# A change to a kernel

A Trainium2 kernel in Tile. Each change is traced through the code before it is run; then its result is given, and at the end why.

## The inputs

From the reference program:

~~~python
D_MODEL = 1024
BATCH = 1
SEQ = 1024
DEPTH = 1
DEC_BATCH = 8
DEC_SEQ = 4
PAST_LEN = 1024
PAGE_SIZE = 128
CHUNK = 128
A_GROUPS = 4
A_GROUP_DIM = 128
A_WIDTH = A_GROUPS * A_GROUP_DIM
HEAD_DIM = 64
KV_HEADS = 4
DIL_PAIRS = ((128, 1), (512, 4), (2048, 16))
N_DIL = len(DIL_PAIRS)
Q_HEADS = N_DIL * KV_HEADS
Q_W = Q_HEADS * HEAD_DIM
KV_W = KV_HEADS * HEAD_DIM
BAND = 128
MAX_WINDOW = 2048
C_WIDTH = 512
CONV_W = 3
D_FF = -(-(8 * D_MODEL) // (3 * 256)) * 256
EPS = 1e-6
SPLIT_SIZES = (A_WIDTH, A_WIDTH, Q_W, KV_W, KV_W, C_WIDTH, C_WIDTH, C_WIDTH, D_MODEL, D_MODEL, D_MODEL)
SPLIT_IDX = tuple(sum(SPLIT_SIZES[:i + 1]) for i in range(len(SPLIT_SIZES) - 1))
IN_W = sum(SPLIT_SIZES)
kernel_name = 'hybrid_gated_gmlp_dilated_conv_decoder_step'
_drawn_inputs = setup_inputs
def setup_inputs(seed: int = 0) -> dict:
    key = jax.random.key(seed)
    ks = jax.random.split(key, 24)
    f32 = jnp.float32
    def nrm(i, shape, scale):
        return jax.random.normal(ks[i], shape, f32) * scale
    win = min(MAX_WINDOW, PAST_LEN)
    return {
        'x_prompt': nrm(0, (BATCH, SEQ, D_MODEL), 1.0),
        'x_sample': nrm(1, (DEC_BATCH, DEC_SEQ, D_MODEL), 1.0),
        'cache_k_win': nrm(2, (DEPTH, DEC_BATCH, win, KV_HEADS, HEAD_DIM), 1.0),
        'cache_v_win': nrm(3, (DEPTH, DEC_BATCH, win, KV_HEADS, HEAD_DIM), 1.0),
        'state_conv': nrm(4, (DEPTH, DEC_BATCH, CONV_W - 1, C_WIDTH), 1.0),
        'g_pre_mix': 1.0 + nrm(5, (DEPTH, D_MODEL), 0.02),
        'g_post_mix': 1.0 + nrm(6, (DEPTH, D_MODEL), 0.02),
        'g_pre_ffn': 1.0 + nrm(7, (DEPTH, D_MODEL), 0.02),
        'g_post_ffn': 1.0 + nrm(8, (DEPTH, D_MODEL), 0.02),
        'w_in': nrm(9, (DEPTH, D_MODEL, IN_W), D_MODEL ** -0.5),
        'a_ln_g': 1.0 + nrm(10, (DEPTH, A_WIDTH), 0.02),
        'a_ln_b': nrm(11, (DEPTH, A_WIDTH), 0.02),
        'a_ws': nrm(12, (DEPTH, A_GROUPS, CHUNK, CHUNK), CHUNK ** -0.5),
        'a_bs': 1.0 + nrm(13, (DEPTH, A_GROUPS, CHUNK), 0.02),
        'c_conv_w': nrm(14, (DEPTH, CONV_W, C_WIDTH), CONV_W ** -0.5),
        'c_conv_b': nrm(15, (DEPTH, C_WIDTH), 0.02),
        'w_br_a': nrm(16, (DEPTH, A_WIDTH, D_MODEL), A_WIDTH ** -0.5),
        'w_br_b': nrm(17, (DEPTH, KV_W, D_MODEL), KV_W ** -0.5),
        'w_br_c': nrm(18, (DEPTH, C_WIDTH, D_MODEL), C_WIDTH ** -0.5),
        'b_gate': nrm(19, (DEPTH, 3 * D_MODEL), 0.02),
        'w_o': nrm(20, (DEPTH, D_MODEL, D_MODEL), D_MODEL ** -0.5),
        'w_ff_gate': nrm(21, (DEPTH, D_MODEL, D_FF), D_MODEL ** -0.5),
        'w_ff_up': nrm(22, (DEPTH, D_MODEL, D_FF), D_MODEL ** -0.5),
        'w_ff_down': nrm(23, (DEPTH, D_FF, D_MODEL), D_FF ** -0.5),
    }
def setup_inputs(seed=0):
    import zlib
    import numpy as np
    out = dict(_drawn_inputs(seed))
    spreads = {}
    factors = {'g_post_mix': 3.324,
     'g_pre_ffn': 3.443,
     'g_post_ffn': 56.138,
     'a_ln_g': 19.941,
     'a_ln_b': 20.26,
     'a_bs': 6.192,
     'c_conv_b': 4.378,
     'b_gate': 8.0}
    for name, (base, spread) in spreads.items():
        noise = np.random.default_rng([zlib.crc32(name.encode()), seed]).standard_normal(out[name].shape)
        drawn = base * np.exp(spread * noise) if base else spread * noise
        out[name] = jnp.asarray(drawn.astype(out[name].dtype))
    for name, factor in factors.items():
        out[name] = (out[name] * factor).astype(out[name].dtype)
    return out
~~~

## The kernel

This version passes the check below. Parts that the changes do not touch are left out, as marked.

~~~python
from contextlib import ExitStack, nullcontext
from itertools import chain
import concourse.bass as bass
import concourse.tile as tile
from concourse import mybir
from concourse._compat import with_exitstack
F32 = mybir.dt.float32
F32R = mybir.dt.float32r
AF = mybir.ActivationFunctionType
ALU = mybir.AluOpType
AX = mybir.AxisListType
P = 128
D = 1024
KD = D // P
TP = 1024
TS = 32
T = TP + TS
NB = 3
BW = T // NB
PB = (BW, BW, TP - 2 * BW)
LB = (slice(0, 384), slice(384, 768), slice(768, T))
LW = 384
QW = T // 4
QP = 288
H = 64
NKV = 4
AW = 512
# ... lines 28 to 31 left out
NEG = -1.0e30
REFETCH = 4
NKS = 672
SLOPES = [[2.0 ** (-8.0 * (g * NKV + h + 1) / 12.0) * DIL[g] for h in range(NKV)] for g in range(3)]
U_K, U_UA, U_Q, U_C, U_G = 0, 2, 6, 12, 24
U_BA, U_BC, U_BB = 48, 52, 56
U_O, U_FF = 58, 66
N_UNITS = U_FF + 3 * NF
# ... lines 40 to 51 stand in the diff
@with_exitstack
def tile_decoder_step(ctx: ExitStack, tc: tile.TileContext, i, o):
    nc = tc.nc
    SB, PS = bass.MemoryType.SB, bass.MemoryType.PSUM
    cp = ctx.enter_context(tc.tile_pool(name="cp", bufs=1))
    up = ctx.enter_context(tc.tile_pool(name="up", bufs=32))
    wp = ctx.enter_context(tc.tile_pool(name="wp", bufs=3))
# ... lines 59 to 65 stand in the diff
        serial[0] += 1
        return f"{s}_{serial[0]}"
    def U(dt=F32, w=T):
        return up.tile([P, w], dt, tag="U", name=nm("U"))
    def V(dt=F32):
        return vp.tile([P, T], dt, tag="V", name=nm("V"))
    banks = {"mm": 2, "s": 4, "t": 1, "o": 1}
    turn = [0]
    def psum(tag=None):
        if tag is None:
            turn[0] += 1
            tag = ("mm", "s", "s")[turn[0] % 3]
        return pp.tile([P, 512], F32, tag=tag, name=nm(tag), bufs=banks[tag])
    def norm_bank():
        return psum("t")
    def const(name, shape, src=None, dt=F32):
        t = cp.tile(shape, dt, tag=name, name=name)
        if src is not None:
            fill(t, src)
        return t
    def small(shape, tag, bufs=2, dt=F32):
        return sp.tile(shape, dt, tag=tag, name=nm(tag), bufs=bufs)
    def tmp(tag="ta"):
        return small([P, 2 * QW], tag, 3)
# ... lines 90 to 92 left out
    def split(x, hi, lo, eng=None):
        nc.scalar.copy(hi, x)
        (eng or nc.vector).tensor_tensor(out=lo, in0=x, in1=hi.bitcast(F32), op=ALU.subtract)
    as_written = [False]
# ... lines 97 to 99 left out
    def mm3(out, w, x, start, stop, onto=False):
        matmul(out, w[0], x[0], start=start, stop=False, skip_group_check=onto)
        matmul(out, w[0], x[1], start=False, stop=False, skip_group_check=onto)
        matmul(out, w[1], x[0], start=False, stop=stop, skip_group_check=onto)
    order = _unit_order()
    ready, fetched, pace = [], [0], [None]
    def load(n):
        raw = wp.tile([P, 1024], F32, tag="wr", name=nm("wr"), bufs=3)
        pace[0] = nc.sync.dma_start(out=raw, in_=i["w"][n])
        return raw
    def fill(out, in_):
        with tc.issue_after(pace[0].ins):
            nc.sync.dma_start(out=out, in_=in_)
    def fetch(n, spare=False, raw=None):
        raw = raw or load(n)
        if spare:
            kept = U_O <= n < U_O + REFETCH + 2
            hi, lo = (V(F32R) if kept else U(F32R))[:, :1024], (V(F32R) if n == U_O + REFETCH else U(F32R))[:, :1024]
        else:
            hi = wp.tile([P, 1024], F32R, tag="wh", name=nm("wh"), bufs=3)
            lo = wp.tile([P, 1024], F32R, tag="wl", name=nm("wl"), bufs=3)
        split(raw, hi, lo, nc.gpsimd if U_O <= n < U_O + KD and not spare else None)
        return hi, lo
    def ahead(n):
        while len(ready) < n and fetched[0] < len(order):
            m, spare = order[fetched[0]]
            ready.append((m, fetch(m, spare)))
            fetched[0] += 1
    def unit(n, more=1):
        ahead(1 + more)
        m, halves = ready.pop(0)
        assert m == n, (m, n)
        return halves
    def bs(b):
        return slice(b * BW, (b + 1) * BW)
# ... lines 135 to 142 left out
        ps = norm_bank()
# ... lines 144 to 159 left out
    G_PM, G_QM, G_PF, G_QF, V_BG, V_CW, V_CB = 0, 8, 16, 24, 32, 56, 68
    def vec(off):
        return vecs[:, off : off + 1]
    h_hi = [U(F32R) for _ in range(KD)]
    h_lo = [U(F32R) for _ in range(KD)]
    def load_blk(src, parts=1, ts=None):
        ts = ts or [U() for _ in range(3)]
# ... lines 167 to 174 left out
    def blk(ts, k):
        return ts[k // 3][:, (k % 3) * BW : (k % 3 + 1) * BW]
    def first_sums(xt):
        sums = []
        for q in range(2):
            ssum = small([P, LW], "ssum", 3)[:, :BW]
            for k in range(4 * q, 4 * q + 4):
                sq = ssum if k % 4 == 0 else tmp()[:, :BW]
                nc.scalar.activation(sq, blk(xt, k), AF.Square)
                if k % 4:
                    nc.vector.tensor_add(ssum, ssum, sq)
            sums.append(ssum)
        return sums
    def proj(w, b, ps):
        for k in range(KD):
            c = slice(k * P, (k + 1) * P)
            mm3(
                ps[:, :BW],
                (w[0][:, c], w[1][:, c]),
                (h_hi[k][:, bs(b)], h_lo[k][:, bs(b)]),
# ... lines 195 to 202 stand in the diff
    after = [last.ins]
# ... lines 204 to 212 stand in the diff
            nc.vector.scalar_tensor_tensor(
                out=lo, in0=x, scalar=vec(G_PM + k), in1=hi.bitcast(F32), op0=ALU.mult, op1=ALU.subtract
# ... lines 215 to 220 stand in the diff
    for k in range(KD):
        if k % 4 == 0:
            cs = slice(k * P, (k + 4) * P)
            nc.sync.dma_start(out=raw[0][:, cs], in_=i["w"][U_K][:, cs])
        nc.sync.dma_start(out=blk(xts[0], k), in_=i["xT"][0][:, k, :])
    raw += [load(U_K + 1), load(U_UA)]
    w4 = [[wp.tile([P, 1024], F32R, tag=t, name=nm(t), bufs=3) for t in ("wh", "wl")]]
# ... lines 228 to 234 stand in the diff
    for b in (1, 2):
        load_blk(i["xT"][b], KD, xts[b])
    for b in range(NB):
# ... lines 238 to 253 stand in the diff
    def wv_half(c):
        wv = []
        for k2 in range(KD // 2):
            raw = wp.tile([P, 1024], F32, tag="wr", name=nm("wr"), bufs=3)
            nc.sync.dma_start(out=raw[:, : 2 * HV], in_=i["wv"][c, k2])
            hi, lo = U(F32R), U(F32R)
            split(raw[:, : 2 * HV], hi[:, : 2 * HV], lo[:, : 2 * HV])
            for q in range(2):
                wv.append((hi[:, q * HV : (q + 1) * HV], lo[:, q * HV : (q + 1) * HV]))
        return wv
    hs = wp.tile([P, 1024], F32R, tag="wh", name=nm("wh"), bufs=3)
    nc.vector.memset(hs.bitcast(F32), 0.0)
    for k in range(KD):
        nc.vector.tensor_copy(hs[:, k * P + 32 : k * P + 64], h_hi[k][:, TP:].bitcast(F32))
        nc.vector.tensor_copy(hs[:, k * P + 64 : k * P + 96], h_lo[k][:, TP:].bitcast(F32))
    kS = const("kS", [P, 2, TS])
    for f in range(2):
        nc.vector.tensor_copy(kS[:, f], kT[f][:, TP:])
    v_dram = dp.tile([TP, 256], F32, tag="v_dram", name="v_dram")
    v_smp = const("v_smp", [TS, 256])
    gv = [U(F32, 1024) for _ in range(5)]
    def gvt(n):
        return gv[n // 2][:, (n % 2) * AW : (n % 2 + 1) * AW]
    mv = const("mv", [P, 9, 2])
    nc.vector.memset(mv, 1.0)
    def va_stats(n, rows):
        st = small([P, 6], "bst")
# ... lines 281 to 296 stand in the diff
        if c:
            v_nat += [U(F32, 1024), U(F32, 1024)]
        for n in range(8):
            tk = slice(n * P, (n + 1) * P)
            ps = psum()
            for k in range(KD):
                nc.tensor.matmul(ps[:, :HV], h_hi[k][:, tk], wv[k][0], start=k == 0, stop=False)
# ... lines 304 to 315 stand in the diff
            if n != 3:
                continue
            ps = psum()
            for k in range(KD):
                nc.tensor.matmul(ps[:96, :HV], hs[:, k * P + 32 : k * P + 128], wv[k][0], start=k == 0, stop=False)
                nc.tensor.matmul(ps[:96, :HV], hs[:, k * P : k * P + 96], wv[k][1], start=False, stop=k == KD - 1)
            lowp = tmp()[:TS, :HV]
            nc.scalar.copy(lowp, ps[32:64, :HV])
            sm = tmp()[:TS, :HV]
            nc.vector.tensor_add(sm, ps[:TS, :HV], lowp)
            lowp2 = tmp()[:TS, :HV]
# ... lines 327 to 336 stand in the diff
    bsb = wsT[:, AW : 2 * AW]
    with tc.issue_after(mark.ins):
        nc.scalar.dma_start(out=ln_g[:, :AW], in_=i["ln"][0:1, :].partition_broadcast(P))
        nc.scalar.dma_start(out=ln_g[:, AW : 2 * AW], in_=i["ln"][1:2, :].partition_broadcast(P))
        nc.scalar.dma_start(out=bsb, in_=i["ln"][2:3, :].partition_broadcast(P))
        nc.scalar.dma_start(out=wsT[:, :AW], in_=i["wsT"])
    wsS = const("wsS", [TS, 4 * TS], i["wsS"])
    nc.gpsimd.affine_select(
        out=wsT[:, :AW],
        in_=wsT[:, :AW],
        pattern=[[0, 4], [1, P]],
        compare_op=ALU.is_ge,
        fill=0.0,
# ... lines 350 to 352 left out
    nc.gpsimd.affine_select(
        out=wsS,
        in_=wsS,
        pattern=[[0, 4], [1, TS]],
        compare_op=ALU.is_ge,
        fill=0.0,
        base=0,
        channel_multiplier=-1,
    )
    for f in range(2, 4):
        w = unit(U_UA + f)
        u = U()
# ... lines 365 to 372 stand in the diff
    nc.vector.reciprocal(rs9, rs9)
    for n in range(9):
        r = P if n < 8 else TS
        x = gvt(n)[:r]
        nc.vector.tensor_scalar(
            out=x, in0=x, scalar1=mv[:r, n, 0:1], scalar2=rs9[:r, n : n + 1], op0=ALU.subtract, op1=ALU.mult
        )
        nc.vector.tensor_mul(x, x, ln_g[:r, :AW])
        nc.vector.tensor_add(x, x, ln_g[:r, AW : 2 * AW])
    nc.scalar.dma_start(out=o["av"], in_=gvt(8)[:TS])
    outs = dp.tile([10, P, T], F32, tag="outs", name="outs")
    for f in range(4):
        u = uT[f]
        fs = slice(f * P, (f + 1) * P)
        for half in range(2):
            ps = psum("s")
# ... lines 389 to 394 left out
            nc.vector.tensor_tensor(out=pv, in0=pv, in1=bb, op=ALU.add)
            uh = u[:, half * 512 : (half + 1) * 512]
            nc.vector.tensor_tensor(out=uh, in0=ps, in1=uh, op=ALU.mult)
        ps = psum("s")
        nc.tensor.matmul(
            ps[:, :TS], gvt(8)[:TS, fs], wsS[:, f * TS : (f + 1) * TS], start=True, stop=True
        )
        pv = ps[:, :TS].rearrange("p (b t) -> p b t", t=4)
        bb = bsb[:, f * P : f * P + 4].unsqueeze(1).to_broadcast([P, 8, 4])
        nc.vector.tensor_tensor(out=pv, in0=pv, in1=bb, op=ALU.add)
        nc.vector.tensor_tensor(out=u[:, TP:], in0=ps[:, :TS], in1=u[:, TP:], op=ALU.mult)
        nc.scalar.dma_start(out=outs[f], in_=u)
    qs = const("qs", [P, 2, 8, 32])
    nc.gpsimd.memset(qs, 0.0)
    st_dram = dp.tile([TP, 3, 8], F32, tag="st_dram", name="st_dram")
# ... lines 410 to 422 stand in the diff
        qT = U(F32, TP)
        for b in range(NB):
            ps = psum("mm")
            proj(w, b, ps)
            regroup(qT, ps, g, b)
            if b == 2:
# ... lines 429 to 441 stand in the diff
    for g in range(3):
        if g == 0:
            kg, vg = kT, v_nat
        else:
            kg = [U(F32, TP), U(F32, TP)]
            for f in range(2):
                d = DIL[g]
                nc.gpsimd.tensor_copy(
                    kg[f].rearrange("p (c a) -> p c a", c=d),
                    kT[f][:, :TP].rearrange("p (a c) -> p c a", c=d),
# ... lines 452 to 470 left out
        for hp in range(2):
# ... lines 472 to 475 left out
            bias = U()[:, :512].rearrange("p (h k) -> p h k", h=2)
# ... lines 477 to 498 left out
            for n in range(8):
# ... lines 500 to 502 left out
                k0 = (n - nk + 1) * P
                if n % 2 == 0:
                    pss = [psum("s"), psum("s")]
                pt = tmp()[:, :512].rearrange("p (h k) -> p h k", h=2)
                nmax = small([P, 2], "nmax", 4)
                for h in range(2):
                    hs_ = slice(h * 64, (h + 1) * 64)
# ... lines 510 to 517 left out
                    nc.vector.tensor_tensor_reduce(
# ... lines 519 to 521 left out
                        scale=1.0,
# ... lines 523 to 530 left out
                for h in range(2):
                    sc = pt[:, h, : nk * P]
                    nc.scalar.activation(
# ... lines 534 to 536 left out
                        bias=nmax[:, h : h + 1],
# ... lines 538 to 578 left out
        for _ in range(3):
# ... lines 580 to 632 left out
    def branch_in(o0, nk, raw=V):
        xs = []
        for k in range(nk):
            t = raw()
            fill(t, outs[o0 + k])
            hi, lo = U(F32R), U(F32R)
            split(t, hi, lo)
            xs.append((hi, lo))
        return xs
    def mix_groups():
# ... lines 643 to 659 left out
        for g in range(3):
            dst = den if g == 0 else dtmp
# ... lines 662 to 671 left out
        for half in range(2):
# ... lines 673 to 679 left out
        for hp in range(2):
            for g in range(3):
                for half in range(2):
# ... lines 683 to 692 left out
                    n0 = half * 512 // d
                    src = oT[g][hp].rearrange("p (c a) -> p a c", c=d)[:, n0 : n0 + 512 // d, :]
                    psv = ps.rearrange("p (a c) -> p a c", c=d)
                    dst = ob[hp][:, half * 512 : (half + 1) * 512]
# ... lines 697 to 706 left out
    def sample_sum():
# ... lines 708 to 726 left out
        for g in range(3):
            dst = dsum if g == 0 else dt2
# ... lines 729 to 732 left out
        for g in range(3):
            nc.vector.tensor_tensor(out=wv4[:, :, g, :], in0=wv4[:, :, g, :], in1=dsum, op=ALU.mult)
        yield
        tp = psum("t")
        nc.tensor.transpose(tp[:, :4], ws, ident[:4, :4])
        rS = small([P, 4], "rS", 1)
        nc.vector.tensor_copy(rS, tp[:, :4])
        for hp in range(2):
            yield
            ps = psum("t")
            for bg in range(2):
                se = hp * 2 + bg
                nc.vector.scalar_tensor_tensor(
                    out=oS[:, se, :], in0=oS[:, se, :], scalar=rS[:, se : se + 1], in1=hmask, op0=ALU.mult, op1=ALU.mult
                )
                nc.tensor.matmul(ps[:, bg * 16 : bg * 16 + 16], oS[:, se, :], selS, start=True, stop=True)
            obs = small([P, TS], "obs")
            nc.scalar.copy(obs, ps[:, :TS])
            nc.scalar.dma_start(out=outs[4 + hp][:, TP:], in_=obs)
# ... lines 752 to 758 stand in the diff
        nc.vector.tensor_copy(convo[:, f, 0:2], z[:, TP - 2 : TP])
        nc.vector.tensor_copy(convo[:, f, 2:18].rearrange("p (b t) -> p b t", t=2), zs[:, :, 4:6])
        yield
        y = V()
        cw = [vec(V_CW + 3 * f + t) for t in range(3)]
        cb_ = vec(V_CB + f)
        nc.vector.tensor_scalar(
            out=y[:, :TP], in0=z[:, :TP], scalar1=cw[2], scalar2=cb_, op0=ALU.mult, op1=ALU.add
        )
        ys = y[:, TP:].rearrange("p (b t) -> p b t", t=4)
        nc.vector.tensor_scalar(
            out=ys, in0=zs[:, :, 2:6], scalar1=cw[2], scalar2=cb_, op0=ALU.mult, op1=ALU.add
        )
        for s in (1, 2):
            nc.vector.scalar_tensor_tensor(
                out=y[:, s:TP], in0=z[:, : TP - s], scalar=cw[2 - s], in1=y[:, s:TP], op0=ALU.mult, op1=ALU.add
            )
            nc.vector.scalar_tensor_tensor(
                out=ys, in0=zs[:, :, 2 - s : 6 - s], scalar=cw[2 - s], in1=ys, op0=ALU.mult, op1=ALU.add
            )
            yield
        nc.vector.tensor_mul(y, y, yb)
        nc.scalar.dma_start(out=outs[6 + f], in_=y)
        if f == 3:
            nc.scalar.dma_start(out=o["conv"], in_=convo)
        yield
    attn = chain(mix_groups(), *(sample_set(se) for se in range(4)), sample_sum())
    taps = iter(())
# ... lines 787 to 792 stand in the diff
            w = unit(U_C + 3 * f + q)
# ... lines 794 to 822 stand in the diff
        nk = len(xs)
        for k in range(nk):
            c = ((j % (KD // nk)) * nk + k) * P
            mm3(
                ps, (w[0][:, c : c + P], w[1][:, c : c + P]), (xs[k][0][:, ts], xs[k][1][:, ts]),
                k == 0, k == nk - 1,
            )
        dst, s = mg[j][:, ts], sig[:, ts]
# ... lines 831 to 856 stand in the diff
    for q in range(4):
        merge(KD - 1, qs_(q), sig, wbr, xs)
        mx_hi.append([U(F32R), U(F32R)])
        mx_lo.append([U(F32R), U(F32R)])
        for j in range(KD):
            split(mg[j][:, qs_(q)], qblk(mx_hi[q], j), qblk(mx_lo[q], j))
    x1_dram = dp.tile([P, KD, T], F32, tag="x1_dram", name="x1_dram")
    mixes, held, squares = [None] * 4, [], [None]
    def wo_mm(q, f0, f1):
        if f0 == 0:
            mixes[q] = [U(), U()], [U(), U()], tmp("tb")
            first = qblk(mixes[q - 1][0] if q else mx_hi[0], 0)[:, :1].bitcast(F32)
            for t in (*mixes[q][0], *mixes[q][1]):
                nc.gpsimd.tensor_copy(t[:, :1], first)
            for c in range(2):
                nc.sync.dma_start(out=mixes[q][1][c], in_=i["xQ"][q, c])
        mix, _, ssum = mixes[q]
        for f in range(f0, f1):
            if q == 0 or f < REFETCH:
                w = unit(U_O + f)
                if f >= REFETCH:
                    held.append(w)
            else:
                w = held[f - REFETCH]
            ps = psum()[:, :QW]
            for k in range(KD):
                c = slice(k * P, (k + 1) * P)
                mm3(ps, (w[0][:, c], w[1][:, c]), (qblk(mx_hi[q], k), qblk(mx_lo[q], k)), k == 0, k == KD - 1)
            nc.scalar.activation(qblk(mix, f), ps, AF.Copy, scale=vec(G_QM + f))
            if f % 2 == 0:
                squares[0] = tmp() if f else ssum
            sq = squares[0]
            nc.scalar.activation(sq[:, f % 2 * QW : (f % 2 + 1) * QW], ps, AF.Square)
            if f % 2 and f > 1:
                nc.vector.tensor_add(ssum, ssum, sq)
    def folded(s):
        nc.vector.tensor_add(s[:, :QW], s[:, :QW], s[:, QW:])
        return s[:, :QP]
# ... lines 895 to 905 stand in the diff
        r = rstd(folded(ssum))
        s2 = None
        for c in range(2):
            by_token(mix[c], r)
            nc.vector.tensor_add(mix[c], mix[c], x[c])
            for h in range(2):
                sq = tmp() if s2 else tmp("tb")
                nc.scalar.activation(sq, mix[c][:, 2 * h * QW : 2 * (h + 1) * QW], AF.Square)
                if s2:
                    nc.vector.tensor_add(s2, s2, sq)
                else:
                    s2 = sq
            yield
        for c in range(2):
            nc.scalar.dma_start(
                out=x1_dram[:, 4 * c : 4 * c + 4, qs_(q)], in_=mix[c].rearrange("p (f t) -> p f t", f=4)
            )
        s2 = folded(s2)
        yield
        yield
        r = rstd(s2)
        for c in range(2):
            v = x[c].rearrange("p (f t) -> p f t", f=4)
            nc.vector.tensor_tensor(
                out=v, in0=mix[c].rearrange("p (f t) -> p f t", f=4),
                in1=r[:, :QW].unsqueeze(1).to_broadcast([P, 4, QW]), op=ALU.mult,
            )
            for f in range(4 * c, 4 * c + 4):
# ... lines 934 to 1044 stand in the diff
        todo = [wo_norm(q)]
    def as_is(f):
        r = raw_unit(U_FF + f)
        hi = V(F32R)[:, :1024] if f > 1 else ring("wh")
        lo = V(F32R)[:, :1024] if f == 3 else ring("wl")
        split(r, hi, lo)
        return hi, lo
    def quarter(w, q, a):
        for half in range(2):
# ... lines 1054 to 1069 stand in the diff
        firsts.append((w, a))
        for q in range(3):
            quarter(w, q, a)
# ... lines 1073 to 1080 stand in the diff
    for _ in todo[0]:
        pass
    a = U()
    gate_up(DIRECT, w, (0,), a)
# ... lines 1085 to 1095 stand in the diff
    acc = [U() for _ in range(KD)]
    mid.close()
    pd = ctx.enter_context(tc.tile_pool(name="pd", bufs=8, space=PS, reuse_waits="tile"))
    def bank():
        return pd.tile([P, 512], F32, tag="bank", name=nm("bank"), bufs=8)
    norm_bank = bank
    def down_in(f):
        t = U()
        nc.sync.dma_start(out=t, in_=a_dram[f])
        return t, raw_unit(U_FF + 3 * f + 2)
    def down_parts(t, r):
        a, w = (U(F32R), U(F32R)), (ring("wh"), ring("wl"))
        split(r, *w)
        split(t, *a)
        return a, w
    def ff_down(aa, ws, f, ts):
        c = slice(f * P, (f + 1) * P)
# ... lines 1113 to 1139 left out
    def finish(b, r, f0, f1):
        ts = LB[b]
# ... lines 1142 to 1149 left out
    for b, ts in enumerate(LB):
        w = ts.stop - ts.start
        before, sums = sums, [small([P, LW], "ssum", 3)[:, :w]]
# ... lines 1153 to 1176 left out
def _shape_constants(np):
# ... lines 1178 to 1181 left out
    bias = np.full((6, P, 2, 2 * P), NEG)
# ... lines 1183 to 1206 left out
    for hp in range(2):
        for bg in range(2):
            for j in range(4):
                for g in range(3):
                    for h in range(2):
                        for t in range(4):
# ... lines 1213 to 1215 left out
                            row = np.full(NKS, NEG)
# ... lines 1217 to 1316 left out
~~~

## The check

Each version is built for the chip and then run in the instruction-level simulator with its race detector on. The run must end, and the outputs must be finite and agree with the reference within bounds. A version can fail by a data race, a semaphore race, a deadlock, NaN or inf, wrong values, a read of memory that it has not written, or a refusal by the build. The simulator fills memory that was never written with NaN and refuses most reads of bytes that still belong to an earlier tile. Tile gives a tile its slot at its first write; tiles of one tag take their slots in the order in which the code first writes them, while other ready work may be reordered; a deadlock over slots is found when the kernel is built.

## Change 1, to the kernel above

~~~diff
--- before.py
+++ after.py
@@ -40,12 +40,7 @@
 def _unit_order():
     n = [(u, False) for u in range(U_G)]
     n[U_UA + 1] = (U_UA + 1, True)
-    for br, u0 in enumerate((U_BA, U_BC)):
-        for j in range(KD):
-            n.append((U_G + br * 8 + j, False))
-            if j % 2 == 0:
-                n.append((u0 + j // 2, False))
-    n += [(u, False) for u in (U_G + 16, U_BB, *range(U_G + 17, U_G + 21), U_BB + 1, *range(U_G + 21, U_G + 24))]
+    n += [(u, False) for u in (U_G, U_G + 1, *range(U_BA, U_O))]
     n += [(U_O + f, f >= REFETCH) for f in range(KD)]
     n += [(U_O + f, False) for f in range(REFETCH)] * 3
     return n
@@ -59,7 +54,8 @@
     sp = ctx.enter_context(tc.tile_pool(name="sp", bufs=2))
     front = ExitStack()
     vp = front.enter_context(tc.tile_pool(name="vp", bufs=3))
-    pp = front.enter_context(tc.tile_pool(name="pp", bufs=2, space=PS))
+    banked = ExitStack()
+    pp = banked.enter_context(tc.tile_pool(name="pp", bufs=2, space=PS))
     dp = ctx.enter_context(tc.tile_pool(name="dp", bufs=1, space=bass.MemoryType.DRAM))
     serial = [0]
     def nm(s):
@@ -195,8 +191,6 @@
                 k == 0,
                 k == KD - 1,
             )
-    def scaled(out, ps, b):
-        nc.vector.tensor_tensor(out=out, in0=ps[:, :BW], in1=rb[:, bs(b)], op=ALU.mult)
     kT = [V(), V()]
     uT = [U(), U()]
     rb = V()
@@ -204,9 +198,9 @@
     def then(f, *args):
         with tc.issue_after(after[0]):
             return f(*args)
-    def scale_in(b, xt, k0, k1):
+    def scale_in(xt, k0, k1):
         for k in range(k0, k1):
-            x, hi, lo = blk(xt, k), h_hi[k][:, bs(b)], h_lo[k][:, bs(b)]
+            x, hi, lo = blk(xt, k), h_hi[k][:, bs(0)], h_lo[k][:, bs(0)]
             with tc.issue_after(after[0]):
                 last = nc.scalar.activation(hi, x, AF.Copy, scale=vec(G_PM + k))
             after[0] = last.ins
@@ -215,6 +209,20 @@
             )
     def rows_norm(b, xt):
         rstd(*then(first_sums, xt), out=rb[:, bs(b)], soon=False)
+    h_dram = dp.tile([P, KD, T], F32, tag="h_dram", name="h_dram")
+    def normed(b, xt):
+        for k in range(KD):
+            x = blk(xt, k)
+            nc.vector.scalar_tensor_tensor(
+                out=x, in0=x, scalar=vec(G_PM + k), in1=rb[:, bs(b)], op0=ALU.mult, op1=ALU.mult
+            )
+            split(x, h_hi[k][:, bs(b)], h_lo[k][:, bs(b)])
+        for q in range(3):
+            n = min(3, KD - 3 * q)
+            nc.scalar.dma_start(
+                out=h_dram[:, 3 * q : 3 * q + n, bs(b)],
+                in_=xt[q][:, : n * BW].rearrange("p (f t) -> p f t", f=n),
+            )
     xts = [[U() for _ in range(3)] for _ in range(NB)]
     claim(*xts[1], *xts[2])
     raw = [wp.tile([P, 1024], F32, tag="wr", name=nm("wr"), bufs=3)]
@@ -228,7 +236,7 @@
     for k in range(0, KD, 4):
         cs = slice(k * P, (k + 4) * P)
         then(split, raw[0][:, cs], w4[0][0][:, cs], w4[0][1][:, cs])
-        scale_in(0, xts[0], k, k + 4)
+        scale_in(xts[0], k, k + 4)
     for q, (m, spare) in enumerate(order[1:4]):
         w4.append(then(fetch, m, spare, raw[q + 1] if q < 2 else None))
     fetched[0] = 4
@@ -238,16 +246,23 @@
         pss = [psum() for _ in range(4)]
         for f in range(2):
             proj(w4[f], b, pss[f])
-        rows_norm(b, xts[b])
+        if b == 0:
+            rows_norm(0, xts[0])
         if b < NB - 1:
-            scale_in(b + 1, xts[b + 1], 0, KD)
+            rows_norm(b + 1, xts[b + 1])
+            normed(b + 1, xts[b + 1])
         for f in range(2, 4):
             proj(w4[f], b, pss[f])
         for f in range(4):
-            dst = (kT[f] if f < 2 else uT[f - 2])[:, bs(b)]
-            scaled(dst, pss[f], b)
+            dst, ps = (kT[f] if f < 2 else uT[f - 2])[:, bs(b)], pss[f][:, :BW]
+            if b == 0:
+                nc.vector.tensor_tensor(out=dst, in0=ps, in1=rb[:, bs(0)], op=ALU.mult)
+                ps = dst
+            elif f < 2:
+                nc.vector.tensor_copy(dst, ps)
             if f >= 2:
-                nc.scalar.activation(dst, dst, AF.Gelu_apprx_tanh)
+                nc.scalar.activation(dst, ps, AF.Gelu_apprx_tanh)
+    normed(0, xts[0])
     for f in range(2):
         nc.scalar.dma_start(out=o["kT"][f * P : (f + 1) * P, :], in_=kT[f])
     HV = (AW + 256) // 2
@@ -281,16 +296,6 @@
         nc.vector.bn_stats(out=st[:rows], in_=gvt(n)[:rows])
         nc.vector.bn_aggr(out=mv[:rows, n, :], in_=st[:rows])
     ident = const("ident", [P, P], i["ident"])
-    rc = const("rc", [P, 9])
-    row = tmp()[:8, : 2 * P]
-    nc.scalar.dma_start(out=row[:, :P], in_=rb[:1, :TP].rearrange("o (n t) -> o n t", n=8))
-    ps = psum("t")
-    nc.tensor.transpose(ps[:, :8], row[:, :P], ident[:8, :8])
-    nc.tensor.transpose(ps[:TS, 8:9], rb[:1, TP:], ident[:1, :1])
-    nc.vector.tensor_copy(rc[:, :8], ps[:, :8])
-    nc.vector.tensor_copy(rc[:TS, 8:], ps[:TS, 8:9])
-    def rcol(n):
-        return rc[: min(P, T - n * P), n : n + 1]
     v_nat, mark = [], None
     for c in range(2):
         wv = wv_half(c)
@@ -304,12 +309,12 @@
                 nc.tensor.matmul(ps[:, :HV], h_hi[k][:, tk], wv[k][1], start=False, stop=False)
                 nc.tensor.matmul(ps[:, :HV], h_lo[k][:, tk], wv[k][0], start=False, stop=k == KD - 1)
             if c == 0:
-                nc.scalar.activation(gvt(n)[:, :HV], ps[:, :HV], AF.Gelu_apprx_tanh, scale=rcol(n))
+                nc.scalar.activation(gvt(n)[:, :HV], ps[:, :HV], AF.Gelu_apprx_tanh)
             else:
-                gelu = nc.scalar.activation(gvt(n)[:, HV:], ps[:, : AW - HV], AF.Gelu_apprx_tanh, scale=rcol(n))
+                gelu = nc.scalar.activation(gvt(n)[:, HV:], ps[:, : AW - HV], AF.Gelu_apprx_tanh)
                 mark = mark or gelu
                 vt = v_nat[n // 4][:, (n % 4) * 256 : (n % 4 + 1) * 256]
-                nc.vector.tensor_scalar(out=vt, in0=ps[:, AW - HV : HV], scalar1=rcol(n), scalar2=None, op0=ALU.mult)
+                nc.vector.tensor_copy(vt, ps[:, AW - HV : HV])
                 va_stats(n, P)
                 nc.scalar.dma_start(out=o["v"][tk, :], in_=vt)
                 nc.scalar.dma_start(out=v_dram[tk, :], in_=vt)
@@ -327,10 +332,10 @@
             nc.scalar.copy(lowp2, ps[64:96, :HV])
             nc.vector.tensor_add(sm, sm, lowp2)
             if c == 0:
-                nc.scalar.activation(gvt(8)[:TS, :HV], sm, AF.Gelu_apprx_tanh, scale=rcol(8))
+                nc.scalar.activation(gvt(8)[:TS, :HV], sm, AF.Gelu_apprx_tanh)
             else:
-                nc.scalar.activation(gvt(8)[:TS, HV:], sm[:, : AW - HV], AF.Gelu_apprx_tanh, scale=rcol(8))
-                nc.vector.tensor_scalar(out=v_smp, in0=sm[:, AW - HV :], scalar1=rcol(8), scalar2=None, op0=ALU.mult)
+                nc.scalar.activation(gvt(8)[:TS, HV:], sm[:, : AW - HV], AF.Gelu_apprx_tanh)
+                nc.vector.tensor_copy(v_smp, sm[:, AW - HV :])
     va_stats(8, TS)
     nc.scalar.dma_start(out=o["v"][TP:, :], in_=v_smp)
     ln_g, wsT = U(), U()
@@ -365,8 +370,7 @@
         for b in range(NB):
             ps = psum()
             proj(w, b, ps)
-            scaled(u[:, bs(b)], ps, b)
-            nc.scalar.activation(u[:, bs(b)], u[:, bs(b)], AF.Gelu_apprx_tanh)
+            nc.scalar.activation(u[:, bs(b)], ps[:, :BW], AF.Gelu_apprx_tanh)
         uT.append(u)
     rs9 = const("rs9", [P, 9])
     nc.scalar.activation(rs9, mv[:, :, 1], AF.Sqrt, bias=eps_t, scale=1.0)
@@ -410,13 +414,12 @@
     oT = [[None, None] for _ in range(3)]
     def regroup(dst, ps, g, b):
         d, n0, n = DIL[g], b * BW, PB[b]
-        nc.vector.scalar_tensor_tensor(
+        nc.vector.tensor_scalar(
             out=dst[:, :TP].rearrange("p (c a) -> p c a", c=d)[:, :, n0 // d : (n0 + n) // d],
             in0=ps[:, :n].rearrange("p (a c) -> p c a", c=d),
-            scalar=H ** -0.5,
-            in1=rb[:, n0 : n0 + n].rearrange("p (a c) -> p c a", c=d),
+            scalar1=H ** -0.5,
+            scalar2=None,
             op0=ALU.mult,
-            op1=ALU.mult,
         )
     def queries(g, hp):
         w = unit(U_Q + g * 2 + hp)
@@ -429,13 +432,12 @@
                 smp = ps[:, PB[2] : BW].rearrange("p (b t) -> p b t", t=4)
                 for h in range(2):
                     hs_ = slice(h * 64, (h + 1) * 64)
-                    nc.vector.scalar_tensor_tensor(
+                    nc.vector.tensor_scalar(
                         out=qs[hs_, hp, :, g * 8 + h * 4 : g * 8 + h * 4 + 4],
                         in0=smp[hs_],
-                        scalar=H ** -0.5,
-                        in1=rb[hs_, TP:].rearrange("p (b t) -> p b t", t=4),
+                        scalar1=H ** -0.5,
+                        scalar2=None,
                         op0=ALU.mult,
-                        op1=ALU.mult,
                     )
         return qT
     nextq = queries(0, 0)
@@ -752,7 +754,6 @@
     cst = const("cst", [P, 4, 8, 2], i["cst"])
     convo = const("convo", [P, 4, 18])
     def conv(f, z, yb):
-        nc.vector.tensor_mul(z, z, rb)
         zs = small([P, 8, 6], "zs")
         nc.vector.tensor_copy(zs[:, :, 0:2], cst[:, f])
         nc.vector.tensor_copy(zs[:, :, 2:6], z[:, TP:].rearrange("p (b t) -> p b t", t=4))
@@ -787,6 +788,118 @@
     def tick():
         next(taps, None)
         next(attn, None)
+    sets = [[None] * 8, [None] * 8]
+    def qs_(q):
+        return slice(q * QW, (q + 1) * QW)
+    def put(n, x, s):
+        hi, lo = U(F32R), U(F32R)
+        split(x, hi, lo)
+        sets[s][n] = [(hi[:, qs_(k)], lo[:, qs_(k)]) for k in range(4)]
+    def halves(s, b11, b21, b12, b22):
+        def sub(out, a, b):
+            nc.vector.tensor_tensor(out=out, in0=a, in1=b, op=ALU.subtract)
+        sub(b12, b12, b11)
+        sub(b22, b22, b12)
+        put(2, b22, s)
+        yield
+        sub(b11, b22, b11)
+        put(3, b11, s)
+        yield
+        put(4, b12, s)
+        yield
+        sub(b21, b21, b22)
+        put(5, b21, s)
+        yield
+    turns, wx = {"wr": 0, "wh": 0, "wl": 0}, None
+    def ring(tag, dt=F32R):
+        turns[tag] += wx is not None
+        if turns[tag] % 4 == 1:
+            return wx.tile([P, 1024], dt, tag=tag + "x", name=nm(tag), bufs=1)
+        return wp.tile([P, 1024], dt, tag=tag, name=nm(tag), bufs=3)
+    def pair():
+        return pf.tile([P, 1024], F32, tag="pair", name=nm("pair"), bufs=4)
+    def raw_unit(n):
+        t = ring("wr", F32)
+        pace[0] = nc.sync.dma_start(out=t, in_=i["w"][n])
+        return t
+    def halved(n0, n1, spare):
+        r0, r1 = raw_unit(n0), raw_unit(n1)
+        a, b = slice(0, 512), slice(512, 1024)
+        out = {}
+        def parts(n, x, tiles, c):
+            hi, lo = tiles[0][:, c], tiles[1][:, c]
+            split(x, hi, lo)
+            out[n] = hi, lo
+        def total(out, x, y, op):
+            nc.vector.tensor_tensor(out=out, in0=x, in1=y, op=op)
+        t = ring("wh"), ring("wl")
+        parts(0, r0[:, a], t, a)
+        s1 = tmp("tb")[:, :512]
+        total(s1, r1[:, a], r1[:, b], ALU.add)
+        total(r1[:, a], r0[:, a], r1[:, a], ALU.subtract)
+        total(r0[:, a], s1, r0[:, a], ALU.subtract)
+        parts(2, r0[:, a], t, b)
+        t = ring("wh"), ring("wl")
+        parts(1, r0[:, b], t, a)
+        parts(3, r1[:, a], t, b)
+        total(r0[:, b], r0[:, b], r0[:, a], ALU.subtract)
+        h1 = spare(F32R)
+        split(s1, h1[:, a], h1[:, b])
+        out[4] = h1[:, a], h1[:, b]
+        t = ring("wh"), ring("wl")
+        parts(5, r1[:, b], t, a)
+        parts(6, r0[:, b], t, b)
+        return out
+    def banks_for(ss):
+        return psum() if len(ss) == 1 else pair()
+    def product(ps, w, n, ss, start=True):
+        for e, s in enumerate(ss):
+            out = ps[:, e * 512 : e * 512 + QW]
+            for k in range(4):
+                c = slice(k * P, (k + 1) * P)
+                mm3(out, (w[n][0][:, c], w[n][1][:, c]), sets[s][n][k], start and k == 0, k == 3, onto=not start)
+    def by_set(x, ss):
+        return x.rearrange("p (s h t) -> p s h t", s=2, h=2)[:, ss[0] : ss[0] + len(ss)]
+    def seven(w, ss, c11, c22, c21, c12):
+        n = len(ss)
+        def view(ps):
+            return ps.rearrange("p (s t) -> p s t", s=n)[:, :, :QW]
+        def e(tag):
+            return tmp(tag).rearrange("p (s t) -> p s t", s=2)[:, :n]
+        def add(out, ps, y):
+            nc.vector.tensor_tensor(out=out, in0=view(ps), in1=y, op=ALU.add)
+        p1, u2, u3 = e("ta"), e("tb"), e("ta")
+        A, B = banks_for(ss), banks_for(ss)
+        product(A, w, 0, ss)
+        nc.scalar.copy(p1, view(A))
+        product(B, w, 2, ss)
+        add(u2, B, p1)
+        product(A, w, 1, ss, start=False)
+        c11(view(A))
+        C, E = banks_for(ss), banks_for(ss)
+        product(C, w, 3, ss)
+        add(u3, C, u2)
+        product(E, w, 4, ss)
+        t22 = c22(None)
+        t22 = e("tb") if t22 is None else t22
+        add(t22, E, u3)
+        c22(t22)
+        product(C, w, 5, ss, start=False)
+        c21(view(C), u2)
+        product(E, w, 6, ss, start=False)
+        c12(view(E), u2, t22)
+    def left(gen):
+        for _ in gen:
+            pass
+    def quarters(s):
+        ts = []
+        for q in (2 * s, 2 * s + 1):
+            for c in range(2):
+                t = U()
+                fill(t.rearrange("p (f t) -> p f t", f=4), h_dram[:, 4 * c : 4 * c + 4, qs_(q)])
+                ts.append(t)
+        return ts
+    others = iter(())
     for f in range(4):
         z, yb = U(), U()
         for q, dst in enumerate((z, yb)):
@@ -794,29 +907,75 @@
             for b in range(NB):
                 ps = psum("mm")
                 proj(w, b, ps)
-                scaled(dst[:, bs(b)], ps, b)
+                nc.scalar.copy(dst[:, bs(b)], ps[:, :BW])
                 tick()
-        if f == 3:
-            xs_a = branch_in(0, 4, U)
+                if f == 3:
+                    next(others, None)
         w = unit(U_C + 3 * f + 2)
         for b in range(NB):
             ps = psum("mm")
             proj(w, b, ps)
             nc.vector.tensor_tensor(out=z[:, bs(b)], in0=ps[:, :BW], in1=z[:, bs(b)], op=ALU.mult)
             tick()
+        left(taps)
         taps = conv(f, z, yb)
+        if f == 2:
+            left(attn)
+            others = halves(0, *quarters(0))
+    left(others)
+    sig_dram = dp.tile([24, P, T], F32, tag="sig_dram", name="sig_dram")
+    def bias_of(u):
+        return vec(V_BG + (u if u < 8 else u + 8 if u < 16 else u - 8))
+    def sigmoid(out, ps, u):
+        nc.scalar.activation(out, ps, AF.Sigmoid, bias=bias_of(u))
+    for s in range(2):
+        even, odd = qs_(2 * s), qs_(2 * s + 1)
+        sets[s][0] = [(h_hi[k][:, even], h_lo[k][:, even]) for k in range(4)]
+        sets[s][1] = [(h_hi[k][:, even], h_lo[k][:, even]) for k in range(4, KD)]
+        sets[s][6] = [(h_hi[k][:, odd], h_lo[k][:, odd]) for k in range(4, KD)]
+    as_written[0] = True
+    for u in range(2):
+        sig, w = V(), unit(U_G + u)
+        for b in range(NB):
+            ps = psum()
+            proj(w, b, ps)
+            sigmoid(sig[:, bs(b)], ps[:, :BW], u)
+            if u == 0 and b == 0:
+                left(taps)
+                others = halves(1, *quarters(1))
+            next(others, None)
+        nc.scalar.dma_start(out=sig_dram[u], in_=sig)
+    left(others)
+    banked.close()
+    mid = ExitStack()
+    pf = mid.enter_context(tc.tile_pool(name="pf0", bufs=4, space=PS, reuse_waits="tile"))
+    def gates(w, u, ss, a0, a1):
+        v0, v1 = by_set(a0, ss), by_set(a1, ss)
+        def add(out, ps, u2, u):
+            nc.vector.tensor_tensor(out=out, in0=ps, in1=u2, op=ALU.add)
+            sigmoid(out, out, u)
+        def c22(t):
+            if t is not None:
+                sigmoid(t, t, u + 1)
+            return v1[:, :, 1]
+        seven(
+            w, ss, lambda ps: sigmoid(v0[:, :, 0], ps, u), c22,
+            lambda ps, u2: add(v1[:, :, 0], ps, u2, u + 1),
+            lambda ps, u2, t: add(v0[:, :, 1], ps, u2, u),
+        )
+    for u in range(2, 24, 2):
+        w = halved(U_G + u, U_G + u + 1, V)
+        a0, a1 = V(), V()
+        gates(w, u, (0, 1), a0, a1)
+        nc.scalar.dma_start(out=sig_dram[u], in_=a0)
+        nc.scalar.dma_start(out=sig_dram[u + 1], in_=a1)
+    mid.close()
+    banked = ExitStack()
+    pp = banked.enter_context(tc.tile_pool(name="pp1", bufs=2, space=PS, reuse_waits="tile"))
     mg = []
-    def gate_block(w, sig, v, b):
-        ps = psum()
-        proj(w, b, ps)
-        s = sig[:, bs(b)]
-        scaled(s, ps, b)
-        nc.scalar.activation(s, s, AF.Sigmoid, bias=vec(V_BG + v))
-    def gate(u, v):
-        sig, w = V(), unit(u)
-        for b in range(NB):
-            gate_block(w, sig, v, b)
-            tick()
+    def gated(u):
+        sig = V()
+        fill(sig, sig_dram[u])
         return sig
     def merge(j, ts, sig, w, xs, first=False):
         ps = psum()[:, : ts.stop - ts.start]
@@ -831,26 +990,26 @@
         nc.vector.tensor_tensor(out=dst if first else s, in0=ps, in1=s, op=ALU.mult)
         if not first:
             nc.vector.tensor_add(dst, dst, s)
-    for br, (o0, u0, v0) in enumerate(((0, U_BA, 0), (6, U_BC, 16))):
-        xs = branch_in(o0, 4) if br else xs_a
+    xs = branch_in(0, 4, U)
+    for br, (o0, u0) in enumerate(((0, U_BA), (6, U_BC))):
+        if br:
+            xs = branch_in(o0, 4, U)
         for j in range(KD):
-            sig = gate(U_G + br * 8 + j, v0 + j)
+            sig = gated(br * 8 + j)
             if j % 2 == 0:
                 wbr = unit(u0 + j // 2)
             if br == 0:
                 mg.append(U())
             for b in range(NB):
                 merge(j, bs(b), sig, wbr, xs, br == 0)
-    xs = branch_in(4, 2)
+    xs = branch_in(4, 2, U)
     for j in range(KD):
-        sig = gate(U_G + 16 + j, 8 + j)
+        sig = gated(16 + j)
         if j % 4 == 0:
             wbr = unit(U_BB + j // 4)
         if j < KD - 1:
             for b in range(NB):
                 merge(j, bs(b), sig, wbr, xs)
-    def qs_(q):
-        return slice(q * QW, (q + 1) * QW)
     def qblk(ts, k):
         return ts[k // 4][:, (k % 4) * QW : (k % 4 + 1) * QW]
     mx_hi, mx_lo = [], []
@@ -895,11 +1054,6 @@
     def by_token(x, r):
         v = x.rearrange("p (f t) -> p f t", f=4)
         nc.vector.tensor_tensor(out=v, in0=v, in1=r[:, :QW].unsqueeze(1).to_broadcast([P, 4, QW]), op=ALU.mult)
-    sets = [[None] * 8, [None] * 8]
-    def put(n, x, s):
-        hi, lo = U(F32R), U(F32R)
-        split(x, hi, lo)
-        sets[s][n] = hi, lo
     def wo_norm(q):
         mix, x, ssum = mixes[q]
         yield
@@ -934,111 +1088,34 @@
                 nc.scalar.activation(qblk(x, f), qblk(x, f), AF.Copy, scale=vec(G_PF + f))
             put(((0, 1), (7, 6))[q % 2][c], x[c], q // 2)
             yield
-    def halves(s):
-        (b11, b21), (b12, b22) = mixes[2 * s][1], mixes[2 * s + 1][1]
-        def sub(out, a, b):
-            nc.vector.tensor_tensor(out=out, in0=a, in1=b, op=ALU.subtract)
-        sub(b12, b12, b11)
-        sub(b22, b22, b12)
-        put(2, b22, s)
-        yield
-        sub(b11, b22, b11)
-        put(3, b11, s)
-        yield
-        put(4, b12, s)
-        yield
-        sub(b21, b21, b22)
-        put(5, b21, s)
-        yield
     def part(*gens):
         for g in gens:
             if next(g, 1) is None:
                 return
-    turns, wx = {"wr": 0, "wh": 0, "wl": 0}, None
-    def ring(tag, dt=F32R):
-        turns[tag] += wx is not None
-        if turns[tag] % 4 == 1:
-            return wx.tile([P, 1024], dt, tag=tag + "x", name=nm(tag), bufs=1)
-        return wp.tile([P, 1024], dt, tag=tag, name=nm(tag), bufs=3)
-    def pair():
-        return pf.tile([P, 1024], F32, tag="pair", name=nm("pair"), bufs=4)
-    def raw_unit(n):
-        t = ring("wr", F32)
-        nc.sync.dma_start(out=t, in_=i["w"][n])
-        return t
-    def halved(n0, n1):
-        r0, r1 = raw_unit(n0), raw_unit(n1)
-        a, b = slice(0, 512), slice(512, 1024)
-        def both(x):
-            hi, lo = ring("wh"), ring("wl")
-            split(x, hi, lo)
-            return (hi[:, a], lo[:, a]), (hi[:, b], lo[:, b])
-        def put(out, x, y, op):
-            nc.vector.tensor_tensor(out=out, in0=x, in1=y, op=op)
-        a11, a12 = both(r0)
-        s1 = tmp("tb")[:, :512]
-        put(s1, r1[:, a], r1[:, b], ALU.add)
-        put(r1[:, a], r0[:, a], r1[:, a], ALU.subtract)
-        put(r0[:, a], s1, r0[:, a], ALU.subtract)
-        put(r0[:, b], r0[:, b], r0[:, a], ALU.subtract)
-        s2, s4 = both(r0)
-        h1 = U(F32R)
-        split(s1, h1[:, a], h1[:, b])
-        s3, a22 = both(r1)
-        return a11, a12, s2, s3, (h1[:, a], h1[:, b]), a22, s4
-    def banks_for(ss):
-        return psum() if len(ss) == 1 else pair()
-    def product(ps, w, n, ss, start=True):
-        for e, s in enumerate(ss):
-            out = ps[:, e * 512 : e * 512 + QW]
-            for k in range(4):
-                c = slice(k * P, (k + 1) * P)
-                x = [t[:, k * QW : (k + 1) * QW] for t in sets[s][n]]
-                mm3(out, (w[n][0][:, c], w[n][1][:, c]), x, start and k == 0, k == 3, onto=not start)
-    def view(ps, ss):
-        return ps.rearrange("p (s t) -> p s t", s=len(ss))[:, :, :QW]
     a_dram = dp.tile([NF, P, T], F32, tag="a_dram", name="a_dram")
     def gate_up(f, w, ss, a):
-        n = len(ss)
-        av = a.rearrange("p (s h t) -> p s h t", s=2, h=2)[:, ss[0] : ss[0] + n]
-        def e(tag):
-            return tmp(tag).rearrange("p (s t) -> p s t", s=2)[:, :n]
-        def add(out, ps, y):
-            nc.vector.tensor_tensor(out=out, in0=view(ps, ss), in1=y, op=ALU.add)
-        p1, u2, u3, t22 = e("ta"), e("tb"), e("ta"), e("tb")
-        A, B = banks_for(ss), banks_for(ss)
-        product(A, w, 0, ss)
-        nc.scalar.copy(p1, view(A, ss))
-        product(B, w, 2, ss)
-        add(u2, B, p1)
-        product(A, w, 1, ss, start=False)
-        nc.scalar.activation(av[:, :, 0], view(A, ss), AF.Silu)
-        C, E = banks_for(ss), banks_for(ss)
-        product(C, w, 3, ss)
-        add(u3, C, u2)
-        product(E, w, 4, ss)
-        add(t22, E, u3)
-        product(C, w, 5, ss, start=False)
-        t21 = e("ta")
-        add(t21, C, u2)
-        nc.vector.tensor_tensor(out=av[:, :, 0], in0=t21, in1=av[:, :, 0], op=ALU.mult)
-        product(E, w, 6, ss, start=False)
-        add(av[:, :, 1], E, u2)
-        nc.scalar.activation(av[:, :, 1], av[:, :, 1], AF.Silu)
-        nc.vector.tensor_tensor(out=av[:, :, 1], in0=t22, in1=av[:, :, 1], op=ALU.mult)
+        av = by_set(a, ss)
+        def up(ps, u2):
+            t = tmp("ta").rearrange("p (s t) -> p s t", s=2)[:, : len(ss)]
+            nc.vector.tensor_tensor(out=t, in0=ps, in1=u2, op=ALU.add)
+            nc.vector.tensor_tensor(out=av[:, :, 0], in0=t, in1=av[:, :, 0], op=ALU.mult)
+        def gate(ps, u2, t22):
+            nc.vector.tensor_tensor(out=av[:, :, 1], in0=ps, in1=u2, op=ALU.add)
+            nc.scalar.activation(av[:, :, 1], av[:, :, 1], AF.Silu)
+            nc.vector.tensor_tensor(out=av[:, :, 1], in0=t22, in1=av[:, :, 1], op=ALU.mult)
+        seven(w, ss, lambda ps: nc.scalar.activation(av[:, :, 0], ps, AF.Silu), lambda t: None, up, gate)
     def spill(f, a):
         nc.scalar.dma_start(out=a_dram[f], in_=a)
     DIRECT = 2
-    as_written[0] = True
     todo = []
-    def tick():
+    def tock():
         for g in todo:
             if next(g, 1) is None:
                 return
     for q in range(4):
         for f in range(KD):
             wo_mm(q, f, f + 1)
-            tick()
+            tock()
         for g in todo:
             for _ in g:
                 pass
@@ -1054,16 +1131,15 @@
             ps = psum()[:, :QW]
             for k in range(KD):
                 c = slice(k * P, (k + 1) * P)
-                x = sets[q // 2][((0, 1), (7, 6))[q % 2][k // 4]]
-                t = slice(k % 4 * QW, (k % 4 + 1) * QW)
-                mm3(ps, (w[half][0][:, c], w[half][1][:, c]), (x[0][:, t], x[1][:, t]), k == 0, k == KD - 1)
+                x = sets[q // 2][((0, 1), (7, 6))[q % 2][k // 4]][k % 4]
+                mm3(ps, (w[half][0][:, c], w[half][1][:, c]), x, k == 0, k == KD - 1)
             if half:
                 nc.vector.tensor_tensor(out=a[:, qs_(q)], in0=ps, in1=a[:, qs_(q)], op=ALU.mult)
             else:
                 nc.scalar.activation(a[:, qs_(q)], ps, AF.Silu)
-            tick()
+            tock()
     firsts = []
-    todo.append(halves(0))
+    todo.append(halves(0, *mixes[0][1], *mixes[1][1]))
     for f in range(DIRECT):
         w = as_is(3 * f), as_is(3 * f + 1)
         a = U()
@@ -1073,8 +1149,8 @@
     for g in todo:
         for _ in g:
             pass
-    todo = [halves(1)]
-    w = halved(U_FF + 3 * DIRECT, U_FF + 3 * DIRECT + 1)
+    todo = [halves(1, *mixes[2][1], *mixes[3][1])]
+    w = halved(U_FF + 3 * DIRECT, U_FF + 3 * DIRECT + 1, U)
     for f, (v, a) in enumerate(firsts):
         quarter(v, 3, a)
         spill(f, a)
@@ -1085,11 +1161,12 @@
     gate_up(DIRECT, w, (1,), a)
     spill(DIRECT, a)
     front.close()
+    banked.close()
     wx = ctx.enter_context(tc.tile_pool(name="wx", bufs=1, reuse_waits="tile"))
     mid = ExitStack()
     pf = mid.enter_context(tc.tile_pool(name="pf", bufs=4, space=PS, reuse_waits="tile"))
     for f in range(DIRECT + 1, NF):
-        w = halved(U_FF + 3 * f, U_FF + 3 * f + 1)
+        w = halved(U_FF + 3 * f, U_FF + 3 * f + 1, U)
         a = U()
         gate_up(f, w, (0, 1), a)
         spill(f, a)
~~~

### Trace

1. The diff hunk by hunk.
- `_unit_order`: after units 0..23 come 24, 25, then 48..57, then the U_O units.
- Pools: `pp` moves from `front` to `banked`.
- `scaled` is removed. `scale_in` serves block 0 only. `h_dram` and `normed` are new and rewrite `h_hi`/`h_lo` with `rb` folded in.
- Block loop: blocks 1 and 2 are normed early, block 0 after the loop.
- `rc`/`rcol` are removed. V, Gelu, query and conv paths lose their `rb` factor.
- New section: `sets`, `put`, `halves`, `ring`, `halved`, `product`, `seven`, `quarters`, the `others` generator, all on tags U, wr, wh, wl, ta, tb.
- Gates: two by `proj`, 22 by `gates` in pool `pf0`, results to `sig_dram`. `pp1` opens afterwards.
- Merge reads `sig_dram` through V tiles; `branch_in` uses U.
- FFN part: old definitions removed, `gate_up` on `seven`, `tock` for `tick`, `banked.close()` added.

2. Unit order. Consumption is `unit(U_G)`, `unit(U_G + 1)`, then U_BA 48..51, U_BC 52..55, U_BB 56, 57, then U_O. `range(U_BA, U_O)` is 48..57 in that order, so `assert m == n` holds.

3. Block scaling. Block 0 is projected with unscaled `h` and multiplied by `rb[:, bs(0)]`; blocks 1 and 2 have `rb` in `h` through `normed(b + 1, ...)` issued before their projections. `normed(0, xts[0])` overwrites block 0 after its projections and before `hs`, `wv` and the other readers. Each later `scaled` is gone along with its factor, which fits. `o["v"]`, `regroup` and `qs` lose `rb` likewise. The values agree.

4. Does removing `rc` leave a name unread? All `rcol(n)` uses are taken out in the same hunks. Nothing printed still reads `rc`.

5. Weight blocks in `halved`. `parts(0)` takes r0 low, `s1` = a21+a22, r1 low becomes a11-a21, r0 low becomes s1-a11, `parts(2)` reads that. `parts(1)` reads r0 high before `total(r0[:, b], ...)`; `parts(6)` reads it after. Indices 0..6 match the former return order a11, a12, s2, s3, s1, a22, s4. The operands of `seven` give C11, C22, C21, C12 to `v0[:, :, 0]`, `v1[:, :, 1]`, `v1[:, :, 0]`, `v0[:, :, 1]`. Bias map: u=0..7 to 0..7, 8..15 to 16..23, 16..23 to 8..15, as formerly.

6. Can the wh ring lock in the gate phase? `unit(U_G + 1)` prefetches U_BA, which keeps one of three wh and one wl slot until `merge`. `halved` writes three wh tiles: (0,2), (1,3), (5,6). With two slots, the third waits for the release of the first, which follows product 2. Products 0 and 2 read only the first tile and run before 1, 3 and 4, so the third slot comes free. The ring closes on two slots.

7. PSUM. `banks` is 2+4+1+1 = 8 banks; `pf0` is four tiles of two banks = 8. `banked.close()` stands before `pf0`, and `mid.close()` before `pp1`. `left(attn)` at f == 2 and `left(taps)` in u == 0 run the generators that use the old `pp` before it closes.

8. V tag, three slots. Per gate pair: `h1` from `spare` = V, plus `a0`, `a1`: three. The next pair's `h1` waits for product 4 and for the first write of `a1` of the former pair and needs nothing later than that. That fits.

9. U tag, 32 slots. Which tiles are live when `halves(1)` finishes?
- `h_hi` and `h_lo`: 8 + 8 = 16. `sets[s][0]` names k 0..3 even, `sets[s][1]` names k 4..7 even, `sets[s][6]` names k 4..7 odd. So all sixteen tiles are read by every `gates` call up to u = 22, and none can go earlier.
- `halves(0, ...)`: `put` for n = 2, 3, 4, 5, each `hi, lo = U(F32R), U(F32R)`: 8 tiles, read by every `gates` call until u = 22. Sum 24.
- `quarters(1)`: four U tiles b11, b21, b12, b22. Sum 28.

10. `halves(1)` by hand. `put(2, b22, 1)`: 30. `sub(b11, b22, b11)`, `put(3, b11, 1)`: 32, then b11 is released: 31. `put(4, b12, 1)` needs two slots; only one is free at first. Does that already lock? `sub(b21, b21, b22)` writes no new tile, so it may be moved ahead, and it is the last reader of b22: 30. Then `put(4)` brings 32 and releases b12: 31.

11. `put(5, b21, 1)`. Live: 16 + 8 + 6 + b21 = 31. `split(x, hi, lo)` first does `nc.scalar.copy(hi, x)`: `hi` takes slot 32. Then `tensor_tensor(out=lo, in0=x, in1=hi...)` makes the first write of `lo` and reads b21 in the same instruction. b21 cannot be released before that instruction, and that instruction cannot start without a slot. This needs 33 slots from `bufs=32`.

12. Can anything else give a slot back? The conv tiles `z`, `yb` are not counted here, nor are any others; they could only add. Set 0 and the `h` tiles wait for the products of u = 22. Product 5 of u = 2 with s = 1 reads `sets[1][5]`, whose `lo` is the blocked tile. Could later products overtake it? Its accumulation into C precedes c21; `as_written[0] = True` keeps the matmuls in the written order, and each later call's product 5 reads the same `sets[1][5]`, so later calls wait too. Every holder waits on the blocked `lo`. A cycle is closed.

13. Does the former code hold the same total? There the base sets were tiles 0, 1, 6, 7 per set, and set 7 is read only by `quarter`, so it goes free: (6 + 8) * 2 = 28, leaving four slots for the source tiles and `h1`. Here the `h` tiles cover odd low k as well and are not freed, so 16 replaces 12 and the spare four are gone. The difference accounts for the count.

14. Remaining places. `gated` reads `sig_dram` written for all 24 units (two by `proj`, 22 by pairs). `branch_in(..., U)` comes after the gates, when `h` and `sets` are finished with. `tock` replaces the second `tick`. These bring no earlier failure.

15. Weighing. Values, weight ring and PSUM close. The U tag needs a 33rd slot at the last `lo` of `halves(1)`, on every schedule, and the cycle is one that the slot allocation meets at build. Lines 135 to 142 and others left out could hardly lower the count, since every tile counted is a printed U. The forecast is a deadlock over U slots.

Verdict before the run: it deadlocks (chance of passing: 7 in 100).

### Result

The version deadlocked.

~~~text
DeadlockException: Deadlock detected!
Tile U_720_4769 (needed by I-4771, InstTensorTensor from kernel.py::91) is waiting for a slot of tag 'U' of pool 'up' (bufs=32); all of that tag's slots are held by U_10_91, U_11_92, U_12_93, U_13_94, U_14_95, U_15_96, U_16_97, U_17_98, U_2_83, U_3_84, U_4_85, U_5_86, U_672_4362, U_673_4363, U_676_4398, U_677_4399, U_679_4430, U_680_4431, U_685_4469, U_686_4470, U_6_87, U_703_4660, U_706_4668, U_707_4669, U_709_4699, U_710_4700, U_712_4729, U_713_4730, U_719_4768, U_7_88, U_8_89, U_9_90.
Tile wr_762_5269 (needed by I-5270, InstDMACopy from kernel.py::823) is waiting for a slot of tag 'wr' of pool 'wp' (bufs=3); all of that tag's slots are held by wr_742_5048, wr_743_5050, wr_761_5267.
Tile wh_747_5062 (needed by I-5064, InstTensorCopy from kernel.py::90) is waiting for a slot of tag 'wh' of pool 'wp' (bufs=3); all of that tag's slots are held by wh_716_4737, wh_731_4853, wh_744_5052.
If the tiles on a line above must be live at the same time, raise bufs= for their tag or give some of them another tag.
  line 1375, in kernel: with tile.TileContext(nc) as tc:
~~~

## Trying a fix

Steps 9 to 11 found it. U_2 to U_17 are the h tiles, U_672 to U_686 the eight of set 0, U_703 is b21, U_706 to U_713 puts 2 to 4, U_719 the last hi, and U_720 the lo wanting a 33rd slot; wr_762 and wh_747 queue behind. One source must leave tag U: b21, read last.

~~~diff
--- before.py
+++ after.py
@@ -896,5 +896,5 @@
         for q in (2 * s, 2 * s + 1):
             for c in range(2):
-                t = U()
+                t = V() if (q, c) == (2, 1) else U()
                 fill(t.rearrange("p (f t) -> p f t", f=4), h_dram[:, 4 * c : 4 * c + 4, qs_(q)])
                 ts.append(t)
~~~

With b21 in V, put(4) peaks at 32 U tiles, b12 and b22 then go, and put(5) ends at 16 + 8 + 8 = 32. V holds b21 beside the two sig tiles; the last conv y goes after its store. The first h1 waits only for those, and b21 no longer waits for the gates. No space is added. The risk is a fault in the gate or merge phase, which the build had not finished. Chance of passing: 80 in 100.

The patched version passed the check.

The run confirms that the build now gets past the U slots and that the check passes; the patched version was not run on a chip. The patch cures the fault and keeps the whole change. b21 holds one of three V slots for a time, so `h1` or a later `sig` may wait for it. "One source must leave tag U" is too strict: the last `lo` in V would also remove the 33rd claim. That variant was not run.

## Why change 1 failed

The rule comes from the code, the text of the check and the message: `bufs=32` for U, and a tile takes its slot at first write. `split` first writes `lo` in the instruction that still reads the source and `hi`, so all three are live together. Before the change, the base tiles that only `quarter` read went free, which left room for the sources.

On a chip. The build stops while the instructions are being ordered, so no program exists and nothing reaches a chip.

The trace in hindsight. The forecast was right, by the real cause, and steps 9 to 11 decided it. Two side remarks are false. Step 1 puts the new section "all on tags U, wr, wh, wl, ta, tb", but `halved` takes `h1` from `spare`, which is V in the gate phase, as step 8 itself counts. Step 7 says of `left(attn)` and `left(taps)` that they "run the generators that use the old `pp`"; the printed `conv` behind `taps` allocates no PSUM, so this holds for `attn` only. Step 10's doubt about b22 is settled: by its likely serial (705) it is not among the holders, which agrees with the `sub` of b21 having gone ahead. Steps 12 and 15 correctly foresaw that no holder gives a slot back and that unprinted lines do not lower the count. Step 14's reading that the later places bring no fault agrees with the patched version, which passed.

To carry over. When a generator of split tiles is moved to a phase where other long-lived tiles share its tag, count the slots at its last split with the source, `hi` and `lo` all live. Include every full tile that a saved slice keeps alive.
